# A change to a kernel

A Trainium2 kernel in Tile for eight cores. Each change is traced through the code before it is run; then its result is given, and at the end why.

## The reference

~~~python
import math
import jax, jax.numpy as jnp
from jax import lax
import numpy as np
D_MODEL = 1024
BATCH = 1
SEQ = 2048
DEPTH = 1
MIX_WIDTH = D_MODEL
ATT_WIDTH = MIX_WIDTH // 2
CONV_WIDTH = MIX_WIDTH - ATT_WIDTH
ATT_HEADS = 4
ATT_DH = ATT_WIDTH // (2 * ATT_HEADS)
ATT_VH = 2 * ATT_DH
CONV_GROUPS = 8
CONV_K = 3
D_FF = ((8 * D_MODEL // 3 + 255) // 256) * 256
N_BUCKETS = 32
MAX_DISTANCE = 128
Q_BLOCK = 128
EPS = 1e-6
IN_WIDTH = 3 * ATT_WIDTH + 3 * CONV_WIDTH
kernel_name = 'hybrid_diffattn_shortconv_encoder'
def rms_norm(x, g):
    xf = x.astype(jnp.float32)
    y = xf * lax.rsqrt(jnp.mean(xf * xf, axis=-1, keepdims=True) + EPS)
    return (y * g.astype(jnp.float32)).astype(x.dtype)
def t5_bucket(rel):
    n_half = N_BUCKETS // 2
    max_exact = n_half // 2
    ret = jnp.where(rel > 0, n_half, 0).astype(jnp.int32)
    n = jnp.abs(rel).astype(jnp.int32)
    nf = jnp.maximum(n, 1).astype(jnp.float32)
    large = max_exact + (jnp.log(nf / max_exact) / math.log(MAX_DISTANCE / max_exact)
                         * (n_half - max_exact)).astype(jnp.int32)
    large = jnp.minimum(large, n_half - 1)
    return ret + jnp.where(n < max_exact, n, large)
def lambda_init_fn(layer_idx):
    return 0.8 - 0.6 * math.exp(-0.3 * layer_idx)
def diff_attention(q, k, v, lam, rel_bias):
    B, S, _ = q.shape
    q = q.reshape(B, S, ATT_HEADS, 2, ATT_DH) * (ATT_DH ** -0.5)
    k = k.reshape(B, S, ATT_HEADS, 2, ATT_DH)
    v = v.reshape(B, S, ATT_HEADS, ATT_VH)
    n_blk = S // Q_BLOCK
    q_blocks = q.reshape(B, n_blk, Q_BLOCK, ATT_HEADS, 2, ATT_DH).transpose(1, 0, 2, 3, 4, 5)
    starts = jnp.arange(n_blk, dtype=jnp.int32) * Q_BLOCK
    k_pos = jnp.arange(S, dtype=jnp.int32)
    def block(args):
        q_blk, start = args
        q_pos = start + jnp.arange(Q_BLOCK, dtype=jnp.int32)
        bucket = t5_bucket(k_pos[None, :] - q_pos[:, None])
        bias = jnp.transpose(rel_bias[bucket], (2, 0, 1)).astype(jnp.float32)
        s = jnp.einsum('bqhcd,bkhcd->bhcqk', q_blk, k,
                       preferred_element_type=jnp.float32) + bias[None, :, None]
        p = jax.nn.softmax(s, axis=-1)
        a = p[:, :, 0] - lam * p[:, :, 1]
        return jnp.einsum('bhqk,bkhe->bqhe', a.astype(v.dtype), v)
    o = lax.map(block, (q_blocks, starts))
    return o.transpose(1, 0, 2, 3, 4).reshape(B, S, ATT_HEADS, ATT_VH)
def short_conv(u, w):
    up = jnp.pad(u, ((0, 0), (1, 1), (0, 0)))
    return up[:, :-2] * w[0] + up[:, 1:-1] * w[1] + up[:, 2:] * w[2]
def setup_float32(seed: int = 0) -> dict:
    key = jax.random.key(0)
    ks = jax.random.split(key, 20)
    f32 = jnp.float32
    nrm = lambda k, shape, scale: jax.random.normal(k, shape, f32) * scale
    return {
        'x': jax.random.normal(ks[0], (BATCH, SEQ, D_MODEL), f32),
        'norm_mix_g': 1.0 + nrm(ks[1], (DEPTH, D_MODEL), 0.02),
        'w_in': nrm(ks[2], (DEPTH, D_MODEL, IN_WIDTH), D_MODEL ** -0.5),
        'lambda_q1': nrm(ks[3], (DEPTH, ATT_DH), 0.1),
        'lambda_k1': nrm(ks[4], (DEPTH, ATT_DH), 0.1),
        'lambda_q2': nrm(ks[5], (DEPTH, ATT_DH), 0.1),
        'lambda_k2': nrm(ks[6], (DEPTH, ATT_DH), 0.1),
        'subln_g': 1.0 + nrm(ks[7], (DEPTH, ATT_VH), 0.02),
        'rel_bias': nrm(ks[8], (N_BUCKETS, ATT_HEADS), 0.5),
        'conv_w': nrm(ks[9], (DEPTH, CONV_K, CONV_WIDTH), CONV_K ** -0.5),
        'w_out': nrm(ks[10], (DEPTH, MIX_WIDTH, D_MODEL), MIX_WIDTH ** -0.5),
        'norm_ffn_g': 1.0 + nrm(ks[11], (DEPTH, D_MODEL), 0.02),
        'w_gate': nrm(ks[12], (DEPTH, D_MODEL, D_FF), D_MODEL ** -0.5),
        'w_up': nrm(ks[13], (DEPTH, D_MODEL, D_FF), D_MODEL ** -0.5),
        'w_down': nrm(ks[14], (DEPTH, D_FF, D_MODEL), D_FF ** -0.5),
        'final_g': 1.0 + nrm(ks[15], (D_MODEL,), 0.02),
    }
def reference_float32(x, norm_mix_g, w_in, lambda_q1, lambda_k1, lambda_q2, lambda_k2, subln_g,
              rel_bias, conv_w, w_out, norm_ffn_g, w_gate, w_up, w_down, final_g):
    B, S, _ = x.shape
    for l in range(DEPTH):
        u = rms_norm(x, norm_mix_g[l])
        proj = jnp.einsum('bsd,de->bse', u, w_in[l])
        q, k, v, bg, cg, hv = jnp.split(
            proj, np.cumsum([ATT_WIDTH, ATT_WIDTH, ATT_WIDTH, CONV_WIDTH, CONV_WIDTH]).tolist(), axis=-1)
        lam_init = lambda_init_fn(l)
        lam = (jnp.exp(jnp.sum(lambda_q1[l].astype(jnp.float32) * lambda_k1[l].astype(jnp.float32)))
               - jnp.exp(jnp.sum(lambda_q2[l].astype(jnp.float32) * lambda_k2[l].astype(jnp.float32)))
               + lam_init)
        att = diff_attention(q, k, v, lam, rel_bias)
        att = rms_norm(att, subln_g[l]) * (1.0 - lam_init)
        att = att.reshape(B, S, ATT_WIDTH)
        conv = bg * short_conv(cg * hv, conv_w[l])
        mixed = jnp.concatenate([att, conv.astype(att.dtype)], axis=-1)
        x = x + jnp.einsum('bse,ed->bsd', mixed, w_out[l])
        z = rms_norm(x, norm_ffn_g[l])
        hid = jax.nn.silu(jnp.einsum('bsd,df->bsf', z, w_gate[l])) * jnp.einsum('bsd,df->bsf', z, w_up[l])
        x = x + jnp.einsum('bsf,fd->bsd', hid, w_down[l])
    return rms_norm(x, final_g)
_drawn_inputs = setup_float32
def setup_float32(seed=0):
    import zlib
    import numpy as np
    out = dict(_drawn_inputs(seed))
    spreads = {}
    factors = {'lambda_q1': 4.691,
     'lambda_k1': 3.414,
     'lambda_q2': 8.0,
     'subln_g': 5.848,
     'norm_ffn_g': 4.87,
     'final_g': 2.859}
    for name, (base, spread) in spreads.items():
        noise = np.random.default_rng([zlib.crc32(name.encode()), seed]).standard_normal(out[name].shape)
        drawn = base * np.exp(spread * noise) if base else spread * noise
        out[name] = __import__('jax').numpy.asarray(drawn.astype(out[name].dtype))
    for name, factor in factors.items():
        out[name] = (out[name] * factor).astype(out[name].dtype)
    return out
def setup_inputs():
    return {k: jnp.asarray(v).astype(jnp.bfloat16) for k, v in setup_float32(0).items()}
def reference(**inputs):
    out = reference_float32(**{k: v.astype(jnp.float32) for k, v in inputs.items()})
    return jax.tree.map(lambda v: v.astype(jnp.bfloat16), out)
~~~

## The kernel

This version passes the check below. Lines that stand in the diff are not repeated here, as marked.

~~~python
# ... lines 1 to 4 stand in the diff
import concourse.tile as tile
from concourse import mybir
F32 = mybir.dt.float32
BF = mybir.dt.bfloat16
# ... lines 9 to 19 stand in the diff
    n_half, max_exact = 16, 8
    ret = np.where(rel > 0, n_half, 0).astype(np.int32)
    n = np.abs(rel).astype(np.int32)
    nf = np.maximum(n, 1).astype(np.float32)
    large = max_exact + (
        np.log(nf / np.float32(max_exact)) / np.float32(math.log(128 / max_exact)) * np.float32(n_half - max_exact)
    ).astype(np.int32)
    large = np.minimum(large, n_half - 1)
    return ret + np.where(n < max_exact, n, large)
def _tables():
# ... lines 30 to 42 stand in the diff
    out = outs[0][:]
    ins = {k: v[:] for k, v in ins.items()}
    onehot_np, per_core_np = _tables()
# ... lines 46 to 57 stand in the diff
        ps = st.enter_context(tc.psum_pool(name="ps", bufs=3))
# ... lines 59 to 78 stand in the diff
        nc.gpsimd.dma_start(out=vec[8:16, :], in_=ins["norm_ffn_g"][0].rearrange("(t p) -> t p", p=128))
        nc.gpsimd.dma_start(out=vec[16:28, :], in_=ins["conv_w"][0].rearrange("k (t p) -> (k t) p", p=128))
# ... lines 81 to 88 stand in the diff
            return t
        wi = w_in.rearrange("(t p) n -> p t n", p=128)
        w_k = load_w(wi[:, :, 512:1024])
# ... lines 92 to 98 stand in the diff
        nc.vector.memset(warm[:], 0.0)
# ... lines 100 to 121 stand in the diff
        msum = cp.tile([128, 2], F32, name="msum")
        def rstd_of(dst, a, b, p=128):
            m = wk.tile([128, 1], F32, name="m", tag="m", bufs=4)
            nc.vector.scalar_tensor_tensor(out=m[:p, :], in0=a, scalar=EPS, in1=b, op0=OP.add, op1=OP.add)
            nc.gpsimd.tensor_tensor(out=dst, in0=m[:p, :], in1=mhalf[:p, 0:1], op=OP.pow)
        def sq_act(src, acc_out, n=D):
            s_ = wk.tile([128, 512], BF, name="sqa", tag="sqa")
            nc.scalar.activation(s_[: src.shape[0], : src.shape[1]], src, ACT.Square, scale=n**-0.5, accum_out=acc_out)
        def sq_dve(src, acc_out, n=D):
            s_ = wk.tile([128, 512], BF, name="sqd", tag="sqd")
            nc.vector.scalar_tensor_tensor(
                out=s_[: src.shape[0], : src.shape[1]], in0=src, scalar=1.0 / n, in1=src, op0=OP.mult, op1=OP.mult,
                accum_out=acc_out,
            )
        ss = cp.tile([128, 3, 2], F32, name="ss")
        rstd = cp.tile([128, 4], F32, name="rstd")
        u = wk.tile([128, 2, D], BF, name="u", tag="P")
        uh = wk.tile([2, D], BF, name="uh", tag="oz")
        uT = ap.tile([128, 8, R + 2], BF, name="uT")
        gm = cp.tile([128, 32], F32, name="gm")
        def norm_sums(rt):
            sq_act(x_sb[:, rt, 0:512], ss[:, rt, 0:1])
            sq_dve(x_sb[:, rt, 512:1024], ss[:, rt, 1:2])
            rstd_of(rstd[:, rt : rt + 1], ss[:, rt, 0:1], ss[:, rt, 1:2])
        def norm_T(rt):
            nc.vector.tensor_scalar_mul(u[:, rt, :], x_sb[:, rt, :], rstd[:, rt : rt + 1])
            tp = ps.tile([128, 8, 128], BF, name="tp", tag="s")
            for t in range(8):
                nc.tensor.transpose(tp[:, t, :], u[:, rt, t * 128 : (t + 1) * 128], ident[:])
            return tp
        def norm_g(rt, tp):
            for a in (0, 4):
                nc.vector.tensor_tensor(
                    out=uT[:, a : a + 4, 1 + rt * 128 : 1 + (rt + 1) * 128],
                    in0=tp[:, a : a + 4, :],
                    in1=gm[:, a : a + 4].unsqueeze(2).to_broadcast([128, 4, 128]),
                    op=OP.mult,
                )
        vps = ps.tile([128, 32], BF, name="vps", tag="s")
        norm_sums(0)
        norm_sums(1)
        nc.tensor.transpose(vps[:, 0:8], vec[0:8, :], ident[0:8, 0:8])
        nc.vector.tensor_copy(out=gm[:, 0:8], in_=vps[:, 0:8])
        tps = [norm_T(0), norm_T(1)]
        norm_g(0, tps[0])
        norm_g(1, tps[1])
# ... lines 168 to 180 stand in the diff
                for t in range(8):
                    nc.tensor.matmul(
# ... lines 183 to 206 stand in the diff
                dma.ins, trigger.name,
                mybir.DependencyInfo(mybir.DependencyClass.Sync, mybir.DependencyReason.DATA), reason="behind the gather",
            )
        w_bg = wp.tile([128, 8, 512], BF, name="w", tag="w")
        gate(nc.sync.dma_start(out=w_bg[:], in_=wi[:, :, 1536:2048]))
        wo = w_out.rearrange("(t p) n -> p t n", p=128)
        w_o = [load_w(wo[:, :, i * 512 : (i + 1) * 512]) for i in range(2)]
        wgr = w_gate.rearrange("(t p) n -> p t n", p=128)
        wur = w_up.rearrange("(t p) n -> p t n", p=128)
        w_g, w_u = [], []
        for i in range(6):
            sl = slice(i * 512, min(DFF, (i + 1) * 512))
            w_g.append(load_w(wgr[:, :, sl]))
            w_u.append(load_w(wur[:, :, sl]))
        wdr = w_down.rearrange("(t p) n -> p t n", p=128)
        w_d = []
        for i in range(6):
            t = wp.tile([128, 4, D], BF, name="w", tag="w")
            n = min(4, NF - 4 * i)
            nc.sync.dma_start(out=t[:, :n, :], in_=wdr[:, 4 * i : 4 * i + n, :])
            w_d.append(t)
        tph = ps.tile([128, 8, 2], BF, name="tph", tag="s")
        for t in range(8):
            nc.tensor.transpose(tph[:, t, :], uh[:, t * 128 : (t + 1) * 128], ident[0:2, 0:2])
        for i, col in ((0, 0), (1, R + 1)):
            nc.vector.tensor_tensor(
                out=uT[:, :, col : col + 1], in0=tph[:, :, i : i + 1], in1=gm[:, 0:8].unsqueeze(2), op=OP.mult
            )
# ... lines 235 to 252 stand in the diff
        for ct in range(4):
            p_ = big()
            for half, w_ in ((0, w_cg), (1, w_hv)):
                for t in range(8):
                    nc.tensor.matmul(
                        p_[:, half, 0 : R + 2], w_[:, t, ct * 128 : (ct + 1) * 128], uT[:, t, :], start=t == 0, stop=t == 7
                    )
            cg = wk.tile([128, R + 2], F32, name="cg", tag="cg")
            g_ = wk.tile([128, R + 2], F32, name="g_", tag="g_")
            nc.scalar.copy(out=cg[:], in_=p_[:, 0, 0 : R + 2])
            nc.vector.tensor_mul(g_[:], cg[:], p_[:, 1, 0 : R + 2])
            nc.vector.tensor_scalar_mul(c4[:, ct, :], g_[:, 0:R], gm[:, 16 + ct : 17 + ct])
            for k in (1, 2):
                nc.vector.scalar_tensor_tensor(
# ... lines 267 to 294 stand in the diff
        nc.vector.tensor_mul(lp[:, 0, :], lam_v[:, 0, :], lam_v[:, 1, :])
        nc.vector.tensor_mul(lp[:, 1, :], lam_v[:, 2, :], lam_v[:, 3, :])
        nc.vector.tensor_reduce(out=ls[:], in_=lp[:], axis=AX.X, op=OP.add)
# ... lines 298 to 387 stand in the diff
                        )
                else:
# ... lines 390 to 453 stand in the diff
                    in0=tp[:, a : a + 4, :],
# ... lines 455 to 489 stand in the diff
            x2 = wk.tile([128, D], F32, name="x2", tag="x2")
            y = wk.tile([128, D], BF, name="y", tag="y")
            for n in range(2):
                sl = slice(n * 512, (n + 1) * 512)
                for f in range(NF):
                    nc.tensor.matmul(
                        p_[:, n, :], hid[:, f, rt * 128 : (rt + 1) * 128],
                        w_d[f // 4][:, f % 4, sl], start=f == 0, stop=f == NF - 1,
                    )
                nc.vector.tensor_tensor(out=x2[:, sl], in0=p_[:, n, :], in1=x1[:, rt, sl], op=OP.add)
                sq_act(x2[:, sl], ss[:, rt, n : n + 1])
                nc.vector.tensor_tensor(out=x2[:, sl], in0=x2[:, sl], in1=fg[:, sl], op=OP.mult)
            rstd_of(rstd[:, rt : rt + 1], ss[:, rt, 0:1], ss[:, rt, 1:2])
            nc.vector.tensor_scalar_mul(y[:, 0:512], x2[:, 0:512], rstd[:, rt : rt + 1])
            nc.scalar.mul(y[:, 512:1024], x2[:, 512:1024], rstd[:, rt : rt + 1])
            yall = wk.tile([128, 8, D], BF, name="yall", tag="yall")
            with tc.collective(replica_groups=[list(range(8))], shared_outs=[yall[:]], sems=1) as cc:
                inc = cc.remote_dma_broadcast_einops(yall[:], y[:], remote_sem=cc.sems[0], repeat="R p f -> S p R f")
                cc.wait_inc(cc.sems[0], inc, acquire=[yall[:]])
            nc.sync.dma_start(out=og[rt], in_=yall[:])
~~~

## The check

Each version is built for the chip and then run in the instruction-level simulator with its race detector on. The run must end, and the outputs must be finite and agree with the reference within bounds. A version can fail by a data race, a semaphore race, a deadlock, NaN or inf, wrong values, a read of memory that it has not written, or a refusal by the build. The simulator fills memory that was never written with NaN and refuses most reads of bytes that still belong to an earlier tile. Tile gives a tile its slot at its first write; tiles of one tag take their slots in the order in which the code first writes them, while other ready work may be reordered; a deadlock over slots is found when the kernel is built.

## Change 1, to the kernel above

~~~diff
--- before.py
+++ after.py
@@ -1,4 +1,5 @@
 import math
+from contextlib import ExitStack
 import numpy as np
 import ml_dtypes
 import concourse.bass as bass
@@ -9,11 +10,13 @@
 ACT = mybir.ActivationFunctionType
 OP = mybir.AluOpType
 AX = mybir.AxisListType
+ET = mybir.EngineType
 D, S, R = 1024, 2048, 256
 H, NF, DFF = 4, 22, 2816
 EPS = 1e-6
 VP = 130
-KVW = 1024 + 2 * H * VP
+VO, QO, CW = R, R + 2 * VP, 2 * R + 2 * VP
+EVERY = [list(range(8))]
 def input_shard_spec():
     return {}
 def _bucket(rel):
@@ -30,13 +33,15 @@
     onehot = np.zeros((32, 512), np.float32)
     m = np.arange(511)
     onehot[_bucket(255 - m), m] = 1.0
-    per_core = np.zeros((8, 128, 16), np.float32)
+    per_core = np.zeros((8, 128, 32), np.float32)
     for p in range(8):
-        per_core[p, :, :8] = (np.arange(8) < p)[None, :]
-        per_core[p, :, 8] = p > 0
-        per_core[p, :, 9] = p < 7
-        per_core[p, 0, 10] = p > 0
-        per_core[p, 1, 10] = p < 7
+        for a in range(2):
+            first = p // 4 * 4 + 2 * a
+            per_core[p, :, a * 8 : a * 8 + 8] = (np.arange(8) < first)[None, :]
+            per_core[p, :, 16 + a] = first > 0
+            per_core[p, :, 18 + a] = first + 2 < 8
+        per_core[p, 0, 20] = p > 0
+        per_core[p, 1, 20] = p < 7
     return onehot, per_core
 def kernel(tc, ins, outs):
     nc = tc.nc
@@ -46,12 +51,13 @@
     onehot_d = nc.inline_tensor(onehot_np.astype(ml_dtypes.bfloat16), name="onehot")
     core_d = nc.inline_tensor(per_core_np, name="percore")
     ident_d = nc.inline_tensor(np.eye(128, dtype=np.float32).astype(ml_dtypes.bfloat16), name="ident")
-    scratch = nc.dram_tensor("bias_rows", [128, H, 512], BF)
+    scratch = nc.dram_tensor("bias_rows", [128, 512], BF)
     x = ins["x"][0]
     w_in, w_out = ins["w_in"][0], ins["w_out"][0]
     w_gate, w_up, w_down = ins["w_gate"][0], ins["w_up"][0], ins["w_down"][0]
     pid = nc.partition_id()
-    from contextlib import ExitStack
+    head = pid % 4
+    base = (pid // 4) * 4
     with ExitStack() as st:
         cp = st.enter_context(tc.sbuf_pool(name="const", bufs=1))
         wp = st.enter_context(tc.sbuf_pool(name="wts", bufs=10))
@@ -59,20 +65,20 @@
         sa = ExitStack()
         ap = sa.enter_context(tc.sbuf_pool(name="attn", bufs=1))
         wk = sa.enter_context(tc.sbuf_pool(name="work", bufs=2))
-        st.enter_context(tc.manual_schedule(engines={mybir.EngineType.PE, mybir.EngineType.Activation, mybir.EngineType.DVE}))
+        st.enter_context(tc.manual_schedule(engines={ET.PE, ET.Activation, ET.DVE}))
         x_sb = cp.tile([128, 2, D], BF, name="x_sb")
-        xh = ap.tile([2, D], BF, name="xh")
-        core = cp.tile([128, 16], F32, name="core")
+        xh = wk.tile([2, D], BF, name="xh", tag="oz")
+        core = cp.tile([128, 32], F32, name="core")
         ident = cp.tile([128, 128], BF, name="ident")
         vec = ap.tile([32, 128], BF, name="vec")
-        relb = cp.tile([32, H], BF, name="relb")
-        far = cp.tile([128, 2, H], BF, name="far")
+        relb = cp.tile([32, 1], BF, name="relb")
+        far = cp.tile([128, 2], BF, name="far")
         onehot = ap.tile([32, 512], BF, name="onehot")
         lam_v = ap.tile([128, 4, 64], BF, name="lam_v")
         fg = cp.tile([128, D], BF, name="fg")
         for rt in range(2):
             nc.sync.dma_start(out=x_sb[:, rt, :], in_=x[bass.ds(pid * R + rt * 128, 128), :])
-        nc.scalar.dma_start(out=relb[:], in_=ins["rel_bias"])
+        nc.scalar.dma_start(out=relb[:], in_=ins["rel_bias"][:, bass.ds(head, 1)])
         nc.scalar.dma_start(out=onehot[:], in_=onehot_d[:])
         nc.scalar.dma_start(out=ident[:], in_=ident_d[:])
         nc.scalar.dma_start(out=vec[0:8, :], in_=ins["norm_mix_g"][0].rearrange("(t p) -> t p", p=128))
@@ -81,8 +87,8 @@
         nc.gpsimd.dma_start(out=vec[28:29, :], in_=ins["subln_g"])
         for i, n in enumerate(("lambda_q1", "lambda_k1", "lambda_q2", "lambda_k2")):
             nc.gpsimd.dma_start(out=lam_v[:, i, :], in_=ins[n].to_broadcast([128, 64]))
-        nc.gpsimd.dma_start(out=far[:, 0, :], in_=ins["rel_bias"][15:16, :].to_broadcast([128, H]))
-        nc.gpsimd.dma_start(out=far[:, 1, :], in_=ins["rel_bias"][31:32, :].to_broadcast([128, H]))
+        nc.gpsimd.dma_start(out=far[:, 0 : 1], in_=ins["rel_bias"][15:16, bass.ds(head, 1)].to_broadcast([128, 1]))
+        nc.gpsimd.dma_start(out=far[:, 1 : 2], in_=ins["rel_bias"][31:32, bass.ds(head, 1)].to_broadcast([128, 1]))
         def load_w(src):
             t = wp.tile([128, 8, 512], BF, name="w", tag="w")
             nc.sync.dma_start(out=t[:, :, : src.shape[-1]], in_=src)
@@ -92,7 +98,7 @@
         nc.sync.dma_start(out=xh[0:1, :], in_=x[bass.ds((pid * R + (S - 1)) % S, 1), :])
         nc.sync.dma_start(out=xh[1:2, :], in_=x[bass.ds((pid * R + R) % S, 1), :])
         nc.sync.dma_start(out=core[:], in_=core_d[bass.ds(pid, 1), :, :].rearrange("o p f -> (o p) f"))
-        w_v = load_w(wi[:, :, 1024:1536])
+        w_q = load_w(wi[:, :, 0:512])
         def big():
             return ps.tile([128, 2, 512], F32, name="s", tag="s")
         warm = cp.tile([128, 128], BF, name="warm")
@@ -100,22 +106,16 @@
         wps = ps.tile([128, 128], F32, name="wps", tag="acc", bufs=1)
         for _ in range(28):
             nc.tensor.matmul(wps[:], warm[:], warm[:], start=True, stop=True)
-        rows = wk.tile([128, H, 512], BF, name="rows", tag="P")
-        for hp in range(2):
-            p_ = big()
-            for i in range(2):
-                h = hp * 2 + i
-                nc.tensor.matmul(
-                    p_[:, i, :], relb[:, h : h + 1].to_broadcast([32, 128]), onehot[:], start=True, stop=True
-                )
-            nc.vector.tensor_copy(out=rows[:, hp * 2 : hp * 2 + 2, 0:256], in_=p_[:, :, 0:256])
-            nc.scalar.copy(out=rows[:, hp * 2 : hp * 2 + 2, 256:512], in_=p_[:, :, 256:512])
-        W = ap.tile([128, H, 384], BF, name="W")
-        skew = bass.AP(scratch, 127, [[H * 512 - 1, 128], [512, H], [1, 384]])
+        rows = ap.tile([128, 512], BF, name="rows")
+        p_ = big()
+        nc.tensor.matmul(p_[:, 0, :], relb[:].to_broadcast([32, 128]), onehot[:], start=True, stop=True)
+        nc.vector.tensor_copy(out=rows[:, 0:256], in_=p_[:, 0, 0:256])
+        nc.scalar.copy(out=rows[:, 256:512], in_=p_[:, 0, 256:512])
+        W = ap.tile([128, 384], BF, name="W")
         nc.sync.dma_start(out=scratch[:], in_=rows[:])
-        w_q = load_w(wi[:, :, 0:512])
+        w_v = load_w(wi[:, :, 1024:1536])
         w_cg = load_w(wi[:, :, 2048:2560])
-        nc.sync.dma_start(out=W[:], in_=skew)
+        nc.sync.dma_start(out=W[:], in_=bass.AP(scratch, 127, [[511, 128], [1, 384]]))
         w_hv = load_w(wi[:, :, 2560:3072])
         mhalf = cp.tile([128, 2], F32, name="mhalf")
         nc.gpsimd.memset(mhalf[:], -0.5)
@@ -168,13 +168,13 @@
         sq_act(xh[:, 0:512], ss[0:2, 2, 0:1])
         sq_act(xh[:, 512:1024], ss[0:2, 2, 1:2])
         rstd_of(rstd[0:2, 2:3], ss[0:2, 2, 0:1], ss[0:2, 2, 1:2], p=2)
-        nc.vector.tensor_mul(rstd[0:2, 2:3], rstd[0:2, 2:3], core[0:2, 10:11])
+        nc.vector.tensor_mul(rstd[0:2, 2:3], rstd[0:2, 2:3], core[0:2, 20:21])
         nc.vector.tensor_scalar_mul(uh[:], xh[:], rstd[0:2, 2:3])
-        kv = ap.tile([128, KVW], BF, name="kv")
-        kva = ap.tile([128, 8, KVW], BF, name="kva")
-        qT = ap.tile([128, H, R], BF, name="qT")
-        vv = kv[:, 1024:].rearrange("p (k h e) -> p k h e", k=2, h=H)
-        nc.gpsimd.memset(vv[:, :, :, 128:130], 1.0)
+        kv = wk.tile([128, 8, CW], BF, name="kv", tag="P")
+        kva = ap.tile([128, 8, CW], BF, name="kva")
+        ks = kv[:].rearrange("p (d h) f -> p d h f", d=2)
+        for k in range(2):
+            nc.gpsimd.memset(kv[:, :, VO + k * VP + 128 : VO + (k + 1) * VP], 1.0)
         pk = [big(), ps.tile([128, 2, 512], F32, name="pk1", tag="acc", bufs=1)]
         for rt in range(2):
             for h in range(H):
@@ -183,24 +183,34 @@
                         pk[rt][:, 0, h * 128 : (h + 1) * 128], w_k[:, t, h * 128 : (h + 1) * 128],
                         uT[:, t, 1 + rt * 128 : 129 + rt * 128], start=t == 0, stop=t == 7,
                     )
-            eng = nc.scalar.copy if rt == 0 else nc.vector.tensor_copy
-            eng(
-                out=kv[:, 0:1024].rearrange("p (h k r) -> p k h r", h=H, k=2)[:, rt],
-                in_=pk[rt][:, 0, :].rearrange("p (h r) -> p h r", h=H),
-            )
+            for d, eng in ((0, nc.scalar.copy), (1, nc.vector.tensor_copy)):
+                eng(out=ks[:, d, :, rt * 128 : (rt + 1) * 128], in_=pk[rt][:, 0, :].rearrange("p (h r) -> p h r", h=H))
+        for hp in range(2):
+            p_ = big()
+            for i in range(2):
+                h = hp * 2 + i
+                for t in range(8):
+                    nc.tensor.matmul(
+                        p_[:, i, 0:R], w_q[:, t, h * 128 : (h + 1) * 128], uT[:, t, 1 : R + 1], start=t == 0, stop=t == 7
+                    )
+            for d, eng in ((0, nc.scalar.mul), (1, nc.vector.tensor_scalar_mul)):
+                eng(ks[:, d, hp * 2 : hp * 2 + 2, QO : QO + R], p_[:, :, 0:R], 0.125)
         for rt in range(2):
             p_ = big()
             for t in range(8):
                 nc.tensor.matmul(
                     p_[:, 0, :], uT[:, t, 1 + rt * 128 : 129 + rt * 128], w_v[:, t, :], start=t == 0, stop=t == 7
                 )
-            eng = nc.scalar.copy if rt == 0 else nc.vector.tensor_copy
-            eng(out=vv[:, rt, :, 0:128], in_=p_[:, 0, :].rearrange("p (h e) -> p h e", h=H))
-        cc_stack = ExitStack()
-        cc = cc_stack.enter_context(tc.collective(replica_groups=[list(range(8))], shared_outs=[kva[:]], sems=1))
-        inc = cc.remote_dma_broadcast_einops(kva[:], kv[:], remote_sem=cc.sems[0], repeat="R p f -> S p R f")
-        cc.wait_inc(cc.sems[0], inc, acquire=[kva[:]])
-        cc_stack.close()
+            for d, eng in ((0, nc.scalar.copy), (1, nc.vector.tensor_copy)):
+                eng(
+                    out=ks[:, d, :, VO + rt * VP : VO + rt * VP + 128],
+                    in_=p_[:, 0, :].rearrange("p (h e) -> p h e", h=H),
+                )
+        with tc.collective(replica_groups=EVERY, shared_outs=[kva[:]], sems=1) as cc:
+            inc = cc.remote_dma_broadcast_einops(
+                kva[:], kv[:], remote_sem=cc.sems[0], rearrange="R p S f -> S p R f"
+            )
+            cc.wait_inc(cc.sems[0], inc, acquire=[kva[:]])
         trigger = cc.last_trigger.ins
         def gate(dma):
             tc.add_manual_dep(
@@ -235,18 +245,6 @@
         vps = ps.tile([128, 32], BF, name="vps2", tag="s")
         nc.tensor.transpose(vps[:, 0:29], vec[0:29, :], ident[0:29, 0:29])
         nc.vector.tensor_copy(out=gm[:, 8:29], in_=vps[:, 8:29])
-        for hp in range(2):
-            p_ = big()
-            for i in range(2):
-                h = hp * 2 + i
-                for t in range(8):
-                    nc.tensor.matmul(
-                        p_[:, i, 0:R], w_q[:, t, h * 128 : (h + 1) * 128], uT[:, t, 1 : R + 1], start=t == 0, stop=t == 7
-                    )
-            if hp == 0:
-                nc.scalar.mul(qT[:, 0:2, :], p_[:, :, 0:R], 0.125)
-            else:
-                nc.vector.tensor_scalar_mul(qT[:, 2:4, :], p_[:, :, 0:R], 0.125)
         gate(nc.gpsimd.dma_start(out=fg[:], in_=ins["final_g"].unsqueeze(0).to_broadcast([128, D])))
         mixT = cp.tile([128, 8, R], BF, name="mixT")
         c4 = ap.tile([128, 4, R], F32, name="c4")
@@ -267,28 +265,42 @@
                     out=c4[:, ct, :], in0=g_[:, k : k + R], scalar=gm[:, 16 + 4 * k + ct : 17 + 4 * k + ct],
                     in1=c4[:, ct, :], op0=OP.mult, op1=OP.add,
                 )
-        dfar = cp.tile([128, H], F32, name="dfar")
-        fb = cp.tile([128, 2, H], F32, name="fb")
-        nb = cp.tile([128, 3, H], F32, name="nb")
-        farb = cp.tile([128, H, 8], F32, name="farb")
+        fb = cp.tile([128, 2], F32, name="fb")
+        dfar = cp.tile([128, 1], F32, name="dfar")
+        nb = cp.tile([128, 5], F32, name="nb")
+        farb = cp.tile([128, 16], F32, name="farb")
+        lc = cp.tile([128, 1], F32, name="lc")
         nc.vector.tensor_copy(out=fb[:], in_=far[:])
-        nc.vector.tensor_sub(dfar[:], fb[:, 0, :], fb[:, 1, :])
-        for h in range(H):
+        nc.vector.tensor_sub(dfar[:], fb[:, 0:1], fb[:, 1:2])
+        nc.vector.tensor_scalar(
+            out=farb[:], in0=core[:, 0:16], scalar1=dfar[:], scalar2=fb[:, 1:2], op0=OP.mult, op1=OP.add
+        )
+        nc.vector.tensor_scalar_mul(nb[:, 4:5], fb[:, 1:2], -1.0)
+        for i, col in ((0, 0), (2, 1)):
             nc.vector.tensor_scalar(
-                out=farb[:, h, :], in0=core[:, 0:8], scalar1=dfar[:, h : h + 1], scalar2=fb[:, 1, h : h + 1],
-                op0=OP.mult, op1=OP.add,
-            )
-        nc.vector.tensor_scalar_mul(nb[:, 0, :], fb[:, 1, :], -1.0)
-        nc.vector.tensor_scalar(out=nb[:, 1, :], in0=fb[:, 1, :], scalar1=core[:, 9:10], scalar2=-1.0, op0=OP.mult, op1=OP.mult)
-        nc.vector.tensor_scalar(out=nb[:, 2, :], in0=fb[:, 0, :], scalar1=core[:, 8:9], scalar2=-1.0, op0=OP.mult, op1=OP.mult)
-        E0 = ap.tile([128, H, 2, R], BF, name="E0")
-        E1 = ap.tile([128, H, 128], BF, name="E1")
-        E7 = ap.tile([128, H, 128], BF, name="E7")
-        for h in range(H):
-            nc.scalar.activation(E0[:, h, 0, :], W[:, h, 128:384], ACT.Exp, bias=nb[:, 0, h : h + 1])
-            nc.scalar.activation(E0[:, h, 1, :], W[:, h, 0:256], ACT.Exp, bias=nb[:, 0, h : h + 1])
-            nc.scalar.activation(E1[:, h, :], W[:, h, 0:128], ACT.Exp, bias=nb[:, 1, h : h + 1], scale=core[:, 9:10])
-            nc.scalar.activation(E7[:, h, :], W[:, h, 256:384], ACT.Exp, bias=nb[:, 2, h : h + 1], scale=core[:, 8:9])
+                out=nb[:, i : i + 2], in0=core[:, 16 + i : 18 + i], scalar1=fb[:, col : col + 1], scalar2=-1.0,
+                op0=OP.mult, op1=OP.mult,
+            )
+        expW = ap.tile([128, 384], BF, name="expW")
+        EP = ap.tile([128, 2, 128], BF, name="EP")
+        EN = ap.tile([128, 2, 128], BF, name="EN")
+        nc.scalar.activation(expW[:], W[:], ACT.Exp, bias=nb[:, 4:5])
+        nc.scalar.activation(lc[:], dfar[:], ACT.Exp)
+        for a in range(2):
+            nc.scalar.activation(EP[:, a, :], W[:, 256:384], ACT.Exp, bias=nb[:, a : a + 1], scale=core[:, 16 + a : 17 + a])
+            nc.scalar.activation(EN[:, a, :], W[:, 0:128], ACT.Exp, bias=nb[:, 2 + a : 3 + a], scale=core[:, 18 + a : 19 + a])
+        E = ap.tile([128, 2, 2, 2, 2, 128], BF, name="E")
+        nc.gpsimd.memset(E[:], 1.0)
+        for rt in range(2):
+            for sl in range(2):
+                for kt in range(2):
+                    for m in range(2):
+                        b = 2 * sl + kt - 2 * m - rt
+                        dst = E[:, rt, sl, kt, m, :]
+                        if abs(b) <= 1:
+                            nc.gpsimd.tensor_copy(out=dst, in_=expW[:, (1 - b) * 128 : (2 - b) * 128])
+                        elif b < 0:
+                            nc.gpsimd.tensor_copy(out=dst, in_=lc[:].to_broadcast([128, 128]))
         lp = cp.tile([128, 2, 64], F32, name="lp")
         ls = cp.tile([128, 2], F32, name="ls")
         nlam = cp.tile([128, 1], F32, name="nlam")
@@ -298,90 +310,106 @@
         nc.scalar.activation(ls[:], ls[:], ACT.Exp)
         nc.vector.tensor_sub(nlam[:], ls[:, 1:2], ls[:, 0:1])
         nc.vector.tensor_scalar_add(nlam[:], nlam[:], -(0.8 - 0.6))
+        qT = ap.tile([128, 2, 4, 128], BF, name="qT")
+        nc.vector.tensor_copy(
+            out=qT[:].rearrange("p t m r -> p m t r"),
+            in_=kva[:, bass.ds(base, 4), QO : QO + R].rearrange("p m (t r) -> p m t r", t=2),
+        )
+        ot = [ap.tile([128, 8, 128], BF, name=f"ot{rt}") for rt in range(2)]
+        oa = [ap.tile([128, 8, 128], BF, name=f"oa{rt}") for rt in range(2)]
+        for rt in range(2):
+            nc.gpsimd.memset(ot[rt][:], 0.0)
         def new_acc():
             return ps.tile([128, 2, 512], F32, name="acc", tag="acc", bufs=1)
-        def scores(h, r, P):
+        def acc_view(acc):
+            return acc[:, :, 0:258].rearrange("p q (c e) -> p q c e", c=2)
+        def scores(rt, a, r, P):
             s_ = big()
             for kt in range(2):
                 for c in range(2):
                     nc.tensor.matmul(
                         s_[:, c, kt * R : (kt + 1) * R],
-                        kva[c * 64 : (c + 1) * 64, r, h * R + kt * 128 : h * R + (kt + 1) * 128],
-                        qT[c * 64 : (c + 1) * 64, h, :],
+                        kva[c * 64 : (c + 1) * 64, r, kt * 128 : (kt + 1) * 128],
+                        qT[c * 64 : (c + 1) * 64, rt, 2 * a : 2 * a + 2, :].rearrange("p m r -> p (m r)"),
                         start=True,
                         stop=True,
                     )
-            nc.scalar.activation(P[:, r, :, :], s_[:], ACT.Exp, bias=farb[:, h, r : r + 1])
-        def near(h, P):
-            own = P[:, bass.ds(pid, 1), :, :].rearrange("p o c (k q) -> p (o c) k q", k=2)
+            nc.scalar.activation(P[:, r, :, :], s_[:], ACT.Exp, bias=farb[:, a * 8 + r : a * 8 + r + 1])
+        def near(rt, a, P):
+            own = P[:, bass.ds(base + 2 * a, 2), :, :]
+            e = E[:, rt].rearrange("p s k m r -> p s (k m r)").unsqueeze(2).to_broadcast([128, 2, 2, 512])
+            nc.vector.tensor_tensor(out=own, in0=own, in1=e, op=OP.mult)
+            if rt == 0:
+                edge, tab = P[:, bass.ds((base + 2 * a + 7) % 8, 1), :, 256:384], EP
+            else:
+                edge, tab = P[:, bass.ds((base + 2 * a + 2) % 8, 1), :, 128:256], EN
+            edge = edge.rearrange("p o c q -> p (o c) q")
             nc.vector.tensor_tensor(
-                out=own, in0=own, in1=E0[:, h, :, :].unsqueeze(1).to_broadcast([128, 2, 2, R]), op=OP.mult
-            )
-            nxt = P[:, bass.ds((pid + 1) % 8, 1), :, 128:256].rearrange("p o c q -> p (o c) q")
-            nc.vector.tensor_tensor(
-                out=nxt, in0=nxt, in1=E1[:, h, :].unsqueeze(1).to_broadcast([128, 2, 128]), op=OP.mult
-            )
-            prv = P[:, bass.ds((pid + 7) % 8, 1), :, 256:384].rearrange("p o c q -> p (o c) q")
-            nc.vector.tensor_tensor(
-                out=prv, in0=prv, in1=E7[:, h, :].unsqueeze(1).to_broadcast([128, 2, 128]), op=OP.mult
-            )
-        def values(h, r, qt, P, acc):
+                out=edge, in0=edge, in1=tab[:, a, :].unsqueeze(1).to_broadcast([128, 2, 128]), op=OP.mult
+            )
+        def values(r, m, P, acc):
             for kt in range(2):
                 first, last = r == 0 and kt == 0, r == 7 and kt == 1
                 for c in range(2):
                     nc.tensor.matmul(
-                        acc[:, qt, c * 129 : (c + 1) * 129],
-                        P[:, r, c, kt * R + qt * 128 : kt * R + (qt + 1) * 128],
-                        kva[:, r, 1024 + (kt * H + h) * VP : 1024 + (kt * H + h) * VP + 129],
+                        acc[:, m, c * 129 : (c + 1) * 129],
+                        P[:, r, c, kt * R + m * 128 : kt * R + (m + 1) * 128],
+                        kva[:, r, VO + kt * VP : VO + kt * VP + 129],
                         start=first and c == 0,
                         stop=last,
                         skip_group_check=True,
                     )
         def evac(acc):
             oz = wk.tile([128, 2, 2, 129], F32, name="oz", tag="oz")
-            nc.vector.tensor_copy(out=oz[:], in_=acc[:, :, 0:258].rearrange("p q (c e) -> p q c e", c=2))
+            nc.vector.tensor_copy(out=oz[:], in_=acc_view(acc))
             return oz
-        def combine(oz, qts):
+        def combine(oz, ms):
             z = wk.tile([128, 2, 2], F32, name="z", tag="z")
             o = wk.tile([128, 2, 128], F32, name="o", tag="o")
             an = wk.tile([128, 2, 128], BF, name="an", tag="an")
             so = wk.tile([128, 2], F32, name="so", tag="so")
-            a, b = qts[0], qts[-1] + 1
-            nc.vector.reciprocal(z[:, a:b, :], oz[:, a:b, :, 128])
-            nc.vector.tensor_scalar_mul(z[:, a:b, 1], z[:, a:b, 1], nlam[:, 0:1])
-            for qt in qts:
-                nc.vector.tensor_scalar_mul(o[:, qt, :], oz[:, qt, 0, 0:128], z[:, qt, 0:1])
+            so2 = wk.tile([128, 2], F32, name="so2", tag="so2")
+            lo, hi = ms[0], ms[-1] + 1
+            nc.vector.reciprocal(z[:, lo:hi, :], oz[:, lo:hi, :, 128])
+            nc.vector.tensor_scalar_mul(z[:, lo:hi, 1], z[:, lo:hi, 1], nlam[:, 0:1])
+            for m in ms:
+                nc.vector.tensor_scalar_mul(o[:, m, :], oz[:, m, 0, 0:128], z[:, m, 0:1])
                 nc.vector.scalar_tensor_tensor(
-                    out=o[:, qt, :], in0=oz[:, qt, 1, 0:128], scalar=z[:, qt, 1:2], in1=o[:, qt, :],
+                    out=o[:, m, :], in0=oz[:, m, 1, 0:128], scalar=z[:, m, 1:2], in1=o[:, m, :],
                     op0=OP.mult, op1=OP.add,
                 )
-                sq_dve(o[:, qt, :], so[:, qt : qt + 1], n=128)
-            so2 = wk.tile([128, 2], F32, name="so2", tag="so2")
-            nc.vector.tensor_scalar_add(so2[:, a:b], so[:, a:b], EPS)
-            nc.gpsimd.tensor_tensor(out=so2[:, a:b], in0=so2[:, a:b], in1=mhalf[:, a:b], op=OP.pow)
+                sq_dve(o[:, m, :], so[:, m : m + 1], n=128)
+            nc.vector.tensor_scalar_add(so2[:, lo:hi], so[:, lo:hi], EPS)
+            nc.gpsimd.tensor_tensor(out=so2[:, lo:hi], in0=so2[:, lo:hi], in1=mhalf[:, lo:hi], op=OP.pow)
             return o, so2, an
-        def to_mix(h, res, qts):
-            o, so2, an = res
+        def to_out(rt, a, res):
             tp = ps.tile([128, 2, 128], BF, name="tpa", tag="s")
-            a, b = qts[0], qts[-1] + 1
-            for qt in qts:
-                nc.vector.tensor_scalar_mul(an[:, qt, :], o[:, qt, :], so2[:, qt : qt + 1])
-            for qt in qts:
-                nc.tensor.transpose(tp[:, qt, :], an[:, qt, :], ident[:])
+            for m, (o, so2, an) in enumerate(res if len(res) == 2 else (res, res)):
+                nc.vector.tensor_scalar_mul(an[:, m, :], o[:, m, :], so2[:, m : m + 1])
+                nc.tensor.transpose(tp[:, m, :], an[:, m, :], ident[:])
             nc.vector.tensor_scalar(
-                out=mixT[:, h, a * 128 : b * 128].rearrange("p (q r) -> p q r", r=128), in0=tp[:, a:b, :],
-                scalar1=gm[:, 28:29], scalar2=0.8, op0=OP.mult, op1=OP.mult,
-            )
+                out=ot[rt][:, bass.ds(base + 2 * a, 2), :], in0=tp[:], scalar1=gm[:, 28:29], scalar2=0.8,
+                op0=OP.mult, op1=OP.mult,
+            )
+        def exchange(rt):
+            with tc.collective(replica_groups=EVERY, shared_outs=[oa[rt][:]], sems=1) as cc:
+                inc = cc.remote_dma_broadcast_einops(
+                    oa[rt][:], ot[rt][:], remote_sem=cc.sems[0], rearrange="R p S f -> S p R f"
+                )
+                cc.wait_inc(cc.sems[0], inc, acquire=[oa[rt][:]])
+        def receive(rt):
+            nc.vector.tensor_copy(out=mixT[:, 0:4, rt * 128 : (rt + 1) * 128], in_=oa[rt][:, bass.ds(base, 4), :])
+        passes = [(0, 0), (0, 1), (1, 0), (1, 1)]
         plan = [(), (0, 1, 2), (3, 4, 5), (6, 7)]
-        Pp = accp = resp = None
+        Pp = resp = None
         bgp = ps.tile([128, 4, R], F32, name="bgp", tag="acc", bufs=1)
-        for h in range(H):
+        for n, (rt, a) in enumerate(passes):
             P = wk.tile([128, 8, 2, 512], BF, name="P", tag="P")
             acc = None
             for g in range(4):
                 for r in (2 * g, 2 * g + 1):
-                    scores(h, r, P)
-                if h == 0:
+                    scores(rt, a, r, P)
+                if n == 0:
                     for t in range(8):
                         nc.tensor.matmul(
                             bgp[:, g, :], w_bg[:, t, g * 128 : (g + 1) * 128], uT[:, t, 1 : R + 1], start=t == 0, stop=t == 7
@@ -390,64 +418,47 @@
                     if g == 1:
                         acc = new_acc()
                     for r in plan[g]:
-                        for qt in range(2):
-                            values(h - 1, r, qt, Pp, acc)
+                        for m in range(2):
+                            values(r, m, Pp, acc)
                     if g == 2 and resp is not None:
-                        to_mix(h - 2, resp, (0, 1))
-            if h == 0:
+                        to_out(*passes[n - 2], resp)
+                        if n == 3:
+                            exchange(0)
+            if n == 0:
                 nc.vector.tensor_mul(mixT[:, 4:8, :], c4[:], bgp[:])
             else:
                 oz = evac(acc)
-            near(h, P)
-            if h > 0:
+            near(rt, a, P)
+            if n > 0:
                 resp = combine(oz, (0, 1))
             Pp = P
-        def proj(p_, rt, es, first, last):
+        x1 = cp.tile([128, 2, D], F32, name="x1")
+        zT = cp.tile([128, 8, R], BF, name="zT")
+        hid = cp.tile([128, NF, R], BF, name="hid")
+        po = [None, None]
+        nc.scalar.activation(lc[:], mhalf[:, 0:1], ACT.Silu)
+        def proj(rt, es, first, last):
+            if first:
+                po[rt] = big()
             for n in range(2):
                 for i, e in enumerate(es):
                     nc.tensor.matmul(
-                        p_[:, n, :], mixT[:, e, rt * 128 : (rt + 1) * 128], w_o[n][:, e, :],
+                        po[rt][:, n, :], mixT[:, e, rt * 128 : (rt + 1) * 128], w_o[n][:, e, :],
                         start=first and i == 0, stop=last and i == len(es) - 1,
                     )
-        po = [big(), None]
-        x1 = cp.tile([128, 2, D], F32, name="x1")
         def residual(rt):
             for n in range(2):
                 sl = slice(n * 512, (n + 1) * 512)
                 nc.vector.tensor_tensor(out=x1[:, rt, sl], in0=po[rt][:, n, :], in1=x_sb[:, rt, sl], op=OP.add)
                 sq_act(x1[:, rt, sl], ss[:, rt, n : n + 1])
             rstd_of(rstd[:, rt : rt + 1], ss[:, rt, 0:1], ss[:, rt, 1:2])
-        proj(po[0], 0, (4, 5, 6, 7, 0, 1), True, False)
-        to_mix(2, resp, (0, 1))
-        acc = new_acc()
-        accv = acc[:, :, 0:258].rearrange("p q (c e) -> p q c e", c=2)
-        for r in range(8):
-            values(3, r, 0, Pp, acc)
-        r0 = combine(accv, (0,))
-        proj(po[0], 0, (2,), False, False)
-        for r in range(8):
-            values(3, r, 1, Pp, acc)
-        po[1] = big()
-        proj(po[1], 1, (4, 5, 6, 7), True, False)
-        to_mix(3, r0, (0,))
-        r1 = combine(accv, (1,))
-        proj(po[0], 0, (3,), False, True)
-        residual(0)
-        proj(po[1], 1, (0, 1, 2), False, False)
-        to_mix(3, r1, (1,))
-        proj(po[1], 1, (3,), False, True)
-        sa.close()
-        bp = st.enter_context(tc.sbuf_pool(name="ffn", bufs=1, reuse_waits="tile"))
-        wk = st.enter_context(tc.sbuf_pool(name="work2", bufs=2, reuse_waits="tile"))
-        u2 = bp.tile([128, 2, D], BF, name="u2")
-        zT = bp.tile([128, 8, R], BF, name="zT")
-        hid = bp.tile([128, NF, R], BF, name="hid")
         def scale_T(rt):
-            nc.vector.tensor_scalar_mul(u2[:, rt, 0:512], x1[:, rt, 0:512], rstd[:, rt : rt + 1])
-            nc.scalar.mul(u2[:, rt, 512:1024], x1[:, rt, 512:1024], rstd[:, rt : rt + 1])
+            u2 = wk.tile([128, D], BF, name="u2", tag="P")
+            nc.vector.tensor_scalar_mul(u2[:, 0:512], x1[:, rt, 0:512], rstd[:, rt : rt + 1])
+            nc.scalar.mul(u2[:, 512:1024], x1[:, rt, 512:1024], rstd[:, rt : rt + 1])
             tp = ps.tile([128, 8, 128], BF, name="tp2", tag="s")
             for t in range(8):
-                nc.tensor.transpose(tp[:, t, :], u2[:, rt, t * 128 : (t + 1) * 128], ident[:])
+                nc.tensor.transpose(tp[:, t, :], u2[:, t * 128 : (t + 1) * 128], ident[:])
             for a in (0, 4):
                 nc.vector.tensor_tensor(
                     out=zT[:, a : a + 4, rt * 128 : (rt + 1) * 128],
@@ -455,35 +466,55 @@
                     in1=gm[:, 8 + a : 12 + a].unsqueeze(2).to_broadcast([128, 4, 128]),
                     op=OP.mult,
                 )
-        def gate_up(p_, fp, c0, c1):
+        def ffn_in(fs, c0, c1):
+            n, w = len(fs), c1 - c0
+            p_ = big()
             for half, wl in ((0, w_g), (1, w_u)):
-                for i in range(2):
-                    f = fp * 2 + i
+                for i, f in enumerate(fs):
                     w_, o_ = wl[f // 4], (f % 4) * 128
                     for t in range(8):
                         nc.tensor.matmul(
-                            p_[:, half, i * R + c0 : i * R + c1], w_[:, t, o_ : o_ + 128], zT[:, t, c0:c1],
+                            p_[:, half, i * w : (i + 1) * w], w_[:, t, o_ : o_ + 128], zT[:, t, c0:c1],
                             start=t == 0, stop=t == 7,
                         )
-        def glu(p_, fp):
             sg = wk.tile([128, 512], BF, name="sg", tag="sg")
-            nc.scalar.activation(sg[:], p_[:, 0, :], ACT.Silu)
+            nc.scalar.activation(sg[:, 0 : n * w], p_[:, 0, 0 : n * w], ACT.Silu)
             nc.vector.tensor_tensor(
-                out=hid[:, fp * 2 : fp * 2 + 2, :].rearrange("p a b -> p (a b)"), in0=sg[:], in1=p_[:, 1, :], op=OP.mult
-            )
+                out=hid[:, fs[0] : fs[0] + n, c0:c1], in0=sg[:, 0 : n * w].rearrange("p (a b) -> p a b", a=n),
+                in1=p_[:, 1, 0 : n * w].rearrange("p (a b) -> p a b", a=n), op=OP.mult,
+            )
+        proj(0, (4, 5, 6, 7), True, False)
+        receive(0)
+        proj(0, (0, 1, 2, 3), False, True)
+        residual(0)
+        acc = new_acc()
+        av = acc_view(acc)
+        for r in range(8):
+            values(r, 0, Pp, acc)
+        to_out(1, 0, resp)
+        resp = combine(av, (0,))
+        for r in range(8):
+            values(r, 1, Pp, acc)
         scale_T(0)
+        proj(1, (4, 5, 6, 7), True, False)
+        res1 = combine(av, (1,))
+        ffn_in((0, 1), 0, 128)
+        to_out(1, 1, (resp, res1))
+        exchange(1)
+        ffn_in((2, 3), 0, 128)
+        ffn_in((4, 5), 0, 128)
+        receive(1)
+        proj(1, (0, 1, 2, 3), False, True)
         residual(1)
-        early = [big(), new_acc()]
-        for i in range(2):
-            gate_up(early[i], i, 0, 128)
+        for f in (6, 8, 10):
+            ffn_in((f, f + 1), 0, 128)
         scale_T(1)
-        for i in range(2):
-            gate_up(early[i], i, 128, 256)
-            glu(early[i], i)
-        for fp in range(2, NF // 2):
-            p_ = big()
-            gate_up(p_, fp, 0, R)
-            glu(p_, fp)
+        for f in (0, 4, 8):
+            ffn_in((f, f + 1, f + 2, f + 3), 128, 256)
+        sa.close()
+        wk = st.enter_context(tc.sbuf_pool(name="work2", bufs=2, reuse_waits="tile"))
+        for f in range(12, NF, 2):
+            ffn_in((f, f + 1), 0, R)
         og = out[0].rearrange("(r t p) d -> t p r d", r=8, t=2)
         for rt in range(2):
             p_ = big()
~~~

### Trace

1. The diff in order.
- Constants: VO=256, QO=516, CW=772. `per_core` grows to 32 columns. `scratch` becomes [128,512]. `head` and `base` come from `pid`.
- `xh` moves to tag "oz". `relb` and `far` hold one head. `w_q` and `w_v` swap load order. `rows` and `W` cover one head.
- `kv` becomes [128,8,CW] in tag "P". q joins the exchange, which turns from `repeat` to `rearrange`.
- Bias: `nb`, `farb`, `lc`, `expW`, `EP`, `EN` and a table `E` filled on gpsimd.
- `qT`, `ot` and `oa` are new. Four passes (rt, a) replace four heads, with two more collectives.
- `x1`, `zT` and `hid` move to `cp`; `u2` moves to tag "P". `ffn_in` replaces `gate_up`/`glu`, and `sa.close()` moves later.

2. Layout of `kv`. K fills columns 0:256. V fills 256:384 and 386:514. The memset fills 384:386 and 514:516. Q fills 516:772. All 772 columns of all 8 slots are written, because `ks` splits slot = 4d+h and both d are written, d=0 by ACT and d=1 by DVE. Are two engines reading one PSUM bank of `pk` or `p_` a collision? They touch one PSUM tile, and Tile orders same-bank accesses of two engines within a tensor. No conflict is left.

3. The exchange. With "R p S f -> S p R f", core S receives `kv[:, S]` of source R at `kva[:, R]`. Core S=4d+h thus holds head h=`pid % 4` of all eight sources. `qT` takes slots base..base+3, viewed p m t r, so `qT[:, rt, 2a+m]` is row tile rt of core base+2a+m. That matches `scores`, whose moving operand is [64, 256] and whose output is 256 columns.

4. DRAM bias rows. The element read is 127+511p+j = row p, column 127-p+j. The largest is 127*511+127+383=65407, below 65536. W[p,j] has relative position 128+p-j, so block b sits at column (1-b)*128, as the copies into `E` use. The store and the load both name `scratch`, as the replaced pair did.

5. Bias values by hand. For core 5, base=4 and, with a=1, first=6. `farb[:, 8+r]` is far0 for r<6 and far1 otherwise. In the own pair r=6,7 the base is far1. `E` multiplies by exp(W-far1) for |b|<=1, by exp(far0-far1) for b<-1, and stays 1 for b>1. At |b|=2 the distance is at least 129, so the bucket is saturated.
Edge, rt=0: key tile 2*first-1 is r=5, kt=1, m=0, columns 256:384, corrected from far0 by `EP`.
Edge, rt=1: r=first+2=8 wraps to 0, where `core[:,19]`=0 gives exp(0)=1. On core 0 with a=0, `core[:,16]`=0 does the same. The other parities have |b|>=2 outside the pair. The values agree with the reference.

6. Is `lc` overwritten by the Silu activation before `E` copies it? Both accesses name `lc`, so the later ACT write carries a WAR wait on the gpsimd reads. ACT already issued the Exp write of `lc`, so no cycle forms.

7. Output path. `to_out` writes `ot[rt]` at base+2a and base+2a+1; the rest holds the memset zeros, so nothing unwritten is sent. Receiver S reads `oa[:, base:base+4]`, which are heads 0..3 of its own group. Timing: passes[0] goes out at n=2, passes[1] at n=3, then `exchange(0)`. For rt=1, `to_out(1, 0, resp)` uses the combine made at n=3, which is pass 2. Then `(resp, res1)` supplies m=0 and m=1. A single result has length 3 and a pair has length 2, so the length test selects correctly. Both halves of `tp` are written before the read.

8. Tag "P", two slots: u, kv, P0..P3, u2, u2. P0 needs u gone, which the transposes give. P1 needs kv gone or P0 gone; kv's release depends on its accessors, the broadcast among them. P2 waits for P0, whose `values` end in n=1. The first `u2` waits for P2, read in n=3; the second for P3, whose last `values(r, 1, ...)` precede `scale_T(0)` on PE. Each release other than kv's lies earlier in PE order.
Tag "oz": xh, uh, then three oz. uh is read by the `tph` transposes before the scores, so this closes too.
Tag "o": res1 needs the tile of pass 2, released by `to_out(1, 0, resp)`, which comes first.

9. PSUM tag "s", three slots of two banks. `po[1]` is held from `proj(1, (4, 5, 6, 7), ...)` to `residual(1)`. Beside it run ffn_in's `p_` and `tpa`, on two slots. Would strict rotation block on `po[1]`? Tile allocates from a free pool, so two slots circulate. `acc` has one slot: bgp is read at n=0, and each acc is evacuated before the next `new_acc`.

10. Weights, ten slots: k, q, v, cg, hv, bg, o0, o1, g0, u0. The first six free up for g1,u1,g2,u2,g3,u3. g4 and u4 wait for `w_o`, last read by `proj(1, (0, 1, 2, 3), ...)`. Before that only f=0..5 run, on g0 and g1; before `sa.close()` f reaches 11, on g2. Nothing ahead of that projection needs g4.

11. Engine waits around the new collectives. PE waits for `receive(0)`; DVE reaches it after `near` and `combine` of n=3, whose inputs PE already issued. `exchange(0)` needs only the pass (0,1) output. `exchange(1)` follows the last `to_out`, with two `ffn_in` before `receive(1)`. Every core runs the same order.

12. Coverage of `hid`: columns 0:128 for f=0..11 by pairs, 128:256 by three groups of four (4*128=512, one bank), and f=12..21 at 256. A `start` clears a whole bank's bits, as the Trainium skill's PSUM page states, but the groups in one bank are sequential and each is complete before the next.

13. Space, bytes per partition before padding. `cp` is about 35,246 with hid 11,264 and x1 8,192. `wts` is 81,920. `attn` is 40,288. `work` is 2*25,152+16=50,320. The sum is 207,774 against 212,992 (about 208 KiB by the SBUF page). Rounding of some 25 small tiles adds under 1 KiB. The replaced layout, with `kva` at 33,024, was larger by about 3 KB. It fits.

14. Operands: gpsimd compute touches only SBUF tiles (`E`, `kv`, `ot`, `so2` among them). Dynamic slices sit in free dimensions. The `near` operand is four-dimensional with a zero-step broadcast.

15. Weighing. The riskiest new access is reuse of the `kv` slot by P while a send may still read it; it closes because a tile's release depends on all accessors. Next is the `rearrange` form, whose lowering does not show. No printed line leads to a failure, so the forecast is that the version passes.

Verdict before the run: it passes the check (chance of passing: 77 in 100).

### Result

The version passed the check.

## Why change 1 passed

A near version gave wrong values:

~~~text
AssertionError: relative error 9.867499e-02 > 2e-2
assert 0.09867499464688907 < 0.02
~~~

From that version to this one:

~~~diff
--- before.py
+++ after.py
@@ -437,5 +437,5 @@
         hid = cp.tile([128, NF, R], BF, name="hid")
         po = [None, None]
-        nc.scalar.activation(nlam[:], nlam[:], ACT.Silu)
+        nc.scalar.activation(lc[:], mhalf[:, 0:1], ACT.Silu)
         def proj(rt, es, first, last):
             if first:
~~~

The line most easily wrong is the early Silu, `nc.scalar.activation(lc[:], mhalf[:, 0:1], ACT.Silu)`. Its result is never used. It likely brings the Silu table in ahead of the FFN; the Trainium skill says a switch to another set costs about 2.7 µs. What counts is where it writes.

Printed order gives `lc` one kind of reader: the gpsimd copies `in_=lc[:].to_broadcast([128, 128])` into `E`, all written before the Silu. Tile makes the later write wait for them, and nothing reads `lc` afterwards. `mhalf` is only read, so its -0.5 survives for the later `pow` calls.

The near version wrote `nlam[:], nlam[:]` instead. `nlam` has live readers: `combine` multiplies `z[:, lo:hi, 1]` by `nlam[:, 0:1]`. The calls for passes (0, 0), (0, 1) and (1, 0) precede the Silu. `combine(av, (0,))` and `combine(av, (1,))` follow it, so pass (1, 1) on every core subtracted its second softmax with silu(nlam). Every wait was honoured and every value finite, which fits `relative error 9.867499e-02 > 2e-2`. Only that line differs between the versions, so the message pins it. The rule comes from the code: dependency tracking orders accesses but does not keep a value that a later reader still needs.

On a chip. No chip run of this version is shown, and a pass in the simulator leaves that open.

The trace in hindsight. The forecast was right. Step 6 decided it: it took up the overwrite of `lc` and closed it with the gpsimd reads into `E`. It left unsaid that `lc` has no later reader, and it did not consider `nlam`, which `combine` still needs after that line.

Step 11 is false in "`exchange(0)` needs only the pass (0,1) output": the send reads all of `ot[0]`, which holds passes (0, 0) and (0, 1) plus the memset zeros; both `to_out` calls come earlier, so its conclusion stands. Step 1 is also wrong in two places, without effect on the forecast: `x1` does not move to `cp`, since the removed code already had `x1 = cp.tile([128, 2, D], F32, name="x1")`, and `qT` is not new but reshaped from the removed `qT = ap.tile([128, H, R], BF, name="qT")`. The byte sums of step 13 recount to 207,774.

The result settles step 15's doubt about the `rearrange` lowering, and for this check the reuse of the `kv` slot, which had rested on the send counting as an accessor.

To carry over. When an otherwise unused activation is added only for its side effect, list every later reader of the tile it writes, including calls to helpers defined earlier; an ordered overwrite of a value still needed gives finite wrong results.
